# A change to a kernel

A Trainium2 kernel in raw Bass. Each change is traced through the code before it is run; then its result is given, and at the end why.

## The inputs

From the reference program:

~~~python
D_MODEL = 2048
BATCH = 1
SEQ = 256
DEPTH = 2
GRID_W = 64
N_MEM = 256
EPS = 1e-6
RW_HEADS = 16
RW_HEAD = 64
RW_WIDTH = RW_HEADS * RW_HEAD
W_LORA = 64
A_LORA = 64
V_LORA = 32
G_LORA = 160
RW_GN_EPS = 64e-5
AT_HEADS = 16
AT_KV_HEADS = 4
AT_HEAD = 64
AT_Q = AT_HEADS * AT_HEAD
AT_KV = AT_KV_HEADS * AT_HEAD
Q_BLOCK = 128
ROPE_THETA = 10000.0
X_HEADS = 4
X_HEAD = 128
X_WIDTH = X_HEADS * X_HEAD
D_FF = -(-8 * D_MODEL // (3 * 256)) * 256
RW_COLS = 3 * RW_WIDTH + 2 * W_LORA + 2 * A_LORA + G_LORA
AT_COLS = AT_Q + 2 * AT_KV
GATE_COLS = 2 * D_MODEL
IN_COLS = RW_COLS + AT_COLS + GATE_COLS
kernel_name = "bidir_rwkv7_axial_gqa_hybrid"
~~~

The reference program's inputs, by name, type and shape:

~~~text
x: float32 [1, 256, 2048]
mem: float32 [1, 256, 2048]
n_mix_pre: float32 [2, 2048]
n_mix_post: float32 [2, 2048]
n_x_pre: float32 [2, 2048]
n_x_post: float32 [2, 2048]
n_ffn_pre: float32 [2, 2048]
n_ffn_post: float32 [2, 2048]
n_mem: float32 [2, 2048]
w_in: float32 [2, 2048, 9120]
rw_mu_prev: float32 [2, 3488]
rw_mu_next: float32 [2, 3488]
rw_w0: float32 [2, 2, 1024]
rw_w_up: float32 [2, 2, 64, 1024]
rw_a0: float32 [2, 2, 1024]
rw_a_up: float32 [2, 2, 64, 1024]
rw_g_up: float32 [2, 160, 1024]
rw_v0: float32 [1, 1024]
rw_v_down: float32 [1, 1024, 32]
rw_v_up: float32 [1, 32, 1024]
rw_k_k: float32 [2, 1024]
rw_k_a: float32 [2, 1024]
rw_r_k: float32 [2, 16, 64]
rw_ln_w: float32 [2, 1024]
rw_ln_b: float32 [2, 1024]
w_rw_out: float32 [2, 1024, 2048]
at_q_norm: float32 [2, 64]
at_k_norm: float32 [2, 64]
w_at_out: float32 [2, 1024, 2048]
w_o: float32 [2, 2048, 2048]
x_wq: float32 [2, 2048, 512]
x_wkv: float32 [2, 2048, 1024]
x_wo: float32 [2, 512, 2048]
ffn_wg: float32 [2, 2048, 5632]
ffn_wu: float32 [2, 2048, 5632]
ffn_wd: float32 [2, 5632, 2048]
~~~

## The kernel

This version passes the check below. Parts that the changes do not touch are left out, as marked.

~~~python
from contextlib import ExitStack, contextmanager
import numpy as np
import concourse.bass as bass
from concourse import mybir
F32 = mybir.dt.float32
F32R = mybir.dt.float32r
ALU = mybir.AluOpType
ACT = mybir.ActivationFunctionType
AX_X = mybir.AxisListType.X
P = 128
D_MODEL, SEQ, DEPTH, N_MEM = 2048, 256, 2, 256
GRID_W = 64
EPS = 1e-6
# ... lines 14 to 23 left out
D_FF = -(-8 * D_MODEL // (3 * 256)) * 256
# ... lines 25 to 28 left out
TOK = SEQ // P
KD = D_MODEL // P
UNIT = 512
RING = 8
AHEAD = 6
# ... lines 34 to 61 left out
def shape_constants():
# ... lines 63 to 89 left out
    tok = np.arange(SEQ)
    pos = np.stack([tok // GRID_W, tok % GRID_W]).astype(np.float32)
# ... lines 92 to 94 left out
    put("carry", np.broadcast_to((tok % CHUNK != 0).astype(np.float32), (P, SEQ)))
    return out
class Tally:
    def __init__(self, sem, scale=1):
        self.sem, self.count, self.loop, self.scale = sem, 0, None, scale
    def at(self, back=0):
        n = (self.count - back) * self.scale
        return n if self.loop is None else self.loop[0] * (self.loop[1] * self.scale) + n
    def next(self, n=1):
        self.count += n
        return self.at()
# ... lines 106 to 116 left out
def repeat(eng, times, per):
    start = {t: t.count for t in per}
    with eng.Fori(0, times) as i:
        for t, n in per.items():
            t.loop = (i, n)
        yield i
        for t, n in per.items():
            assert t.count - start[t] == n, (t.sem, t.count - start[t], n)
    for t, n in per.items():
        t.loop = None
        t.count = start[t] + times * n
def encoder_kernel(nc, a, out):
    with ExitStack() as ctx:
        def sb(name, shape):
            return ctx.enter_context(nc.sbuf_tensor("sb_" + name, shape, F32))
        def sem(name):
            return ctx.enter_context(nc.semaphore(name))
        with ExitStack() as places:
            ring_parts, opT_parts, arena_parts, streams_parts, y_at_parts = (
                places.enter_context(nc.sbuf_tensor(f"sb_{name}_parts", shape, F32R))
                for name, shape in (("ring", [P, RING, UNIT]), ("opT", [P, KD, SEQ]), ("arena", [P, 14336]),
                                    ("streams", [P, 5, D_MODEL]), ("y_at", [P, PAIRS, SEQ])))
        ring = sb("ring", [P, RING, UNIT])
        opT = sb("opT", [P, KD, SEQ])
        arena = sb("arena", [P, 14336])
        streams = sb("streams", [P, 5, D_MODEL])
        y_at = sb("y_at", [P, PAIRS, SEQ])
        x = streams[:, 1:5:2, :]
        tok_buf = sb("tok_buf", [P, TOK, D_MODEL])
        rows = sb("rows", [P, 2, TOK, UNIT])
# ... lines 147 to 151 left out
        memv = sb("memv", [P, TOK, X_WIDTH])
        const = sb("const", [P, N_CONST])
        cols = sb("cols", [P, DEPTH, N_COLS])
        cols_mix = sb("cols_mix", [P, DEPTH, 28])
        cols_ka = sb("cols_ka", [P, DEPTH, PAIRS])
        vdown = sb("vdown", [P, PAIRS, V_LORA])
        stat = sb("stat", [P, 64])
# ... lines 159 to 170 left out
        v_at = view(3584, TOK, AT_KV)
# ... lines 172 to 191 left out
        tb = tok_buf[:, :, :].rearrange("p a b -> p (a b)")
# ... lines 193 to 224 left out
        prow = view(0, DEPTH, 2, P)
        junk = view(0, D_MODEL)
        gain_row = view(2048, D_MODEL)
# ... lines 228 to 246 left out
        psum = ctx.enter_context(nc.psum_tensor("psum", [P, 8, 512], F32))
        gates = streams[:, 1:5, :].rearrange("p (t b) d -> p t (b d)", t=TOK).rearrange("p t (u n) -> p u t n", n=UNIT)
        acc = psum[:, 0:4, :].rearrange("p (u t) n -> p u t n", t=TOK)
        work = psum[:, 4:8, :]
        gate_acc = psum[:, 6:8, :]
        x_saved = nc.dram_tensor("x_saved", [P, TOK, D_MODEL], F32, kind="Internal").ap()
# ... lines 253 to 265 left out
        s_mem = sem("mem_landed")
        s_mem_free = sem("tok_buf_free_for_mem")
        s_gain = sem("gain_row_landed")
# ... lines 269 to 275 left out
        s_operand = sem("operand_split")
        s_asked = sem("branch_weights_asked_for")
        s_emptied = sem("unit_emptied")
        s_branch = sem("branch_unit_emptied")
        s_gate = sem("gate_unit_emptied")
        s_x_idle = sem("x_idle_from_vector")
        s_x_saved = sem("x_saved_in_dram")
        s_x_back = sem("x_back_in_place")
        s_rows_free = sem("unit_rows_transposed")
        s_full = sem("work_bank_full")
        s_drained = sem("work_bank_drained")
        s_sfull = sem("scan_bank_full")
        s_sdrained = [sem(f"scan_bank{b}_drained") for b in range(SCAN_BANKS)]
        s_pool = sem("pool_result")
        s_for_pool = sem("vector_result_for_pool")
# ... lines 291 to 296 stand in the diff
        s_for_act = sem("vector_result_for_scalar")
        s_from_act = sem("scalar_result_for_vector")
        s_out = sem("output_stored")
        w_in = a["w_in"]
        C_LORA, C_Q = 3 * RW_WIDTH, RW_COLS
        C_KV, C_G = RW_COLS + AT_Q, RW_COLS + AT_COLS
        def slabs_of(w2d, ncols):
            return w2d.rearrange("(s p) (u n) -> u s p n", p=P, n=ncols)
        rows_landed = Tally(s_rows, 16)
        block = ctx.enter_context(nc.Block())
        @block.sync
        def _(sp):
            slab = Tally(s_used)
            sp.dma_start(const[:, :], a["shape_constants"]).then_inc(s_const, 16)
            sp.dma_start(x, a["x"].rearrange("b (t p) d -> p (b t) d", p=P)).then_inc(s_x, 16)
# ... lines 312 to 323 left out
            for l in range(DEPTH):
                mem_w = slabs_of(a["x_wkv"][l], UNIT)
# ... lines 326 to 328 left out
                rkv = slabs_of(w_in[l][:, 0:3 * RW_WIDTH], UNIT)
                with repeat(sp, 3, {slab: 32}) as i:
# ... lines 331 to 334 left out
                lora = slabs_of(w_in[l][:, C_LORA:C_LORA + UNIT], UNIT)
                for s in range(16):
                    load(whole(lora[0, s]))
                qkv = slabs_of(w_in[l][:, C_Q:C_Q + AT_COLS], UNIT)
# ... lines 339 to 341 left out
                gate_w = slabs_of(w_in[l][:, C_G:C_G + 2 * D_MODEL], UNIT)
                wr, wa = slabs_of(a["w_rw_out"][l], UNIT), slabs_of(a["w_at_out"][l], UNIT)
                with repeat(sp, PAIRS, {slab: 16}) as i:
                    for s in range(16):
                        load(whole(gate_w[i, s]))
                with repeat(sp, 4, {slab: 16}) as i:
# ... lines 348 to 351 left out
                wo = slabs_of(a["w_o"][l], UNIT)
                with repeat(sp, 4, {slab: 16}) as i:
                    for s in range(16):
                        load(whole(wo[i, s]))
                xq = slabs_of(a["x_wq"][l], UNIT)
                for s in range(16):
                    load(whole(xq[0, s]))
                xo = slabs_of(a["x_wo"][l], UNIT)
                for u in range(4):
                    for s in range(4):
                        load(whole(xo[u, s]))
                wg, wu = slabs_of(a["ffn_wg"][l], 256), slabs_of(a["ffn_wu"][l], 256)
                t0 = 0
                for tiles in FF_PARTS:
# ... lines 366 to 368 left out
                    with repeat(sp, n // 2, {slab: 32}) as i:
# ... lines 370 to 372 left out
                    wd = slabs_of(a["ffn_wd"][l][t0 * P:(t0 + tiles) * P, :], UNIT)
                    wd_v = wd.rearrange("(i j) s p n -> j i s p n", j=2)
                    with repeat(sp, 2, {slab: 2 * tiles}) as i:
# ... lines 376 to 383 left out
        def _(pool):
            pool.wait_ge(s_rows_zero, 1)
            for l in range(DEPTH):
# ... lines 387 to 422 left out
            landed = Tally(s_lw, 16)
            for_pool = Tally(s_for_pool)
            gain = Tally(s_gain_free)
            for l in range(DEPTH):
                pool.wait_ge(s_mem_free, l + 1)
                pool.dma_start(tok_buf[:, :, :], a["mem"].rearrange("b (t p) d -> p (b t) d", p=P)).then_inc(s_mem, 16)
# ... lines 429 to 432 left out
                with repeat(pool, PAIRS, {landed: n_lw, for_pool: 1}) as i:
# ... lines 434 to 449 left out
                    for d in range(2):
                        for n in (32, 64):
                            in_n = cst(f"in{n}").rearrange("p (h n) -> p h n", h=2).unsqueeze(1).to_broadcast([P, NCH, 2, HEAD])
                            ins = nc.gpsimd.tensor_tensor(OFF[n][:, d].rearrange("p c (h n) -> p c h n", h=2),
                                                          A_c[:, d].unsqueeze(2).to_broadcast([P, NCH, 2, HEAD]), in_n, ALU.mult)
                    ins.then_inc(s_pool, 1)
                for name in ("n_mix_post", "n_x_post", "n_ffn_post"):
                    if name == "n_x_post":
# ... lines 458 to 460 left out
                        pool.dma_start(x, x_saved if l else a["x"].rearrange("b (t p) d -> p (b t) d", p=P)).then_inc(s_x_back, 16)
                    pool.wait_ge(s_gain_free, gain.next())
                    pool.dma_start(gain_row, a[name][l].partition_broadcast(P)).then_inc(s_gain, 16)
        @block.tensor
        def _(pe):
            slab = Tally(s_used)
            split = Tally(s_split)
            ready = Tally(s_operand)
            emptied = Tally(s_emptied)
            branch = Tally(s_branch)
            branch.next(2)
            gate = Tally(s_gate)
            gate.next()
            full = Tally(s_full)
            for_pe = Tally(s_for_pe)
            lw = Tally(s_lw, 16)
            scan = Banks(Tally(s_sfull), s_sdrained)
            scan_before, scan_last, scan_start = None, [None], [0]
            from_act = Tally(s_act_pe)
            exps = Tally(s_exps)
            from_pool = Tally(s_pool)
            def unit(ub, nslab, operand, width=UNIT, wait=True, between=None):
                if wait:
                    if emptied.count >= 2:
                        pe.wait_ge(s_emptied, emptied.at(1))
                    emptied.next()
                for k in range(nslab):
                    slot = slab.count % RING
                    slab.next()
                    pe.wait_ge(s_split, split.next())
                    high, low = operand(k)
                    w_high, w_low = ring_high[:, slot, 0:width], ring_parts[:, slot, 0:width]
                    for tok in range(TOK):
                        c = slice(tok * P, (tok + 1) * P)
                        nc.tensor.matmul(acc[:, ub, tok, 0:width], high[:, c], w_high, start=k == 0, stop=False)
                        nc.tensor.matmul(acc[:, ub, tok, 0:width], high[:, c], w_low, start=False, stop=False)
                        last = nc.tensor.matmul(acc[:, ub, tok, 0:width], low[:, c], w_high, start=False, stop=k == nslab - 1)
                    last.then_inc(s_used, 1)
                    if between and k == nslab // 2 - 1:
                        between()
            def gate_unit():
                pe.wait_ge(s_gate, gate.at())
                gate.next()
                for k in range(KD):
# ... lines 505 to 507 left out
                    for tok in range(TOK):
                        last = nc.tensor.matmul(gate_acc[:, tok, :], opT[:, k, tok * P:(tok + 1) * P], ring[:, slot, :],
                                                start=k == 0, stop=k == KD - 1)
                        if tok == TOK - 1:
                            last.then_inc(s_used, 1)
                        yield
            def settle():
                if emptied.count:
                    pe.wait_ge(s_emptied, emptied.at())
# ... lines 517 to 527 left out
            def transpose_unit(ub, tiles, lag, aligned=False):
                pe.wait_ge(s_emptied, emptied.at(lag))
                for b0 in range(0, len(tiles), 2):
                    def go(bank):
                        for j, w in enumerate(tiles[b0:b0 + 2]):
                            for tok in range(TOK):
                                c0 = (b0 + j) * P
                                last = nc.tensor.transpose(bank[0:w, j * SEQ + tok * P:j * SEQ + (tok + 1) * P],
                                                           rows[:, ub, tok, c0:c0 + w], ident)
                        return last
                    fill(go, aligned and b0 + 2 >= len(tiles))
            def transpose_tok(n_src=TOK):
                for tok in range(TOK):
                    pe.wait_ge(s_for_pe, for_pe.next())
                    for g in range(KD // 4):
                        def go(bank):
                            for j in range(4):
                                k = 4 * g + j
                                last = nc.tensor.transpose(bank[:, j * P:(j + 1) * P], tok_buf[:, tok, k * P:(k + 1) * P], ident)
# ... lines 547 to 577 left out
            for l in range(DEPTH):
# ... lines 579 to 581 left out
            for l in range(DEPTH):
# ... lines 583 to 587 left out
                with repeat(pe, 3, {slab: 32, split: 32, emptied: 2, full: 4}):
# ... lines 589 to 596 left out
                with repeat(pe, 5, {full: 4, for_pe: 2}):
# ... lines 598 to 601 left out
                def scores(g):
                    if g:
                        pe.wait_ge(s_exps, exps.next())
                    for tile in range(2):
                        for h in range(2):
                            r = slice(h * HEAD, (h + 1) * HEAD)
# ... lines 608 to 630 left out
                if l:
                    pe.wait_ge(s_for_pe, for_pe.next())
                    def low(bank):
                        for j in range(PAIRS):
                            last = nc.tensor.matmul(bank[0:V_LORA, 0:SEQ], vdown[:, j, :], v_all[:, j, :],
                                                    start=j == 0, stop=j == PAIRS - 1)
                        return last
                    fill(low, aligned=True)
                pe.wait_ge(s_for_pe, for_pe.next())
                settle()
                with repeat(pe, PAIRS, {scan.tally: PER_PAIR, for_pe: 4, from_act: 2, from_pool: 1, slab: 16, gate: 1, lw: 7 if l else 6}):
# ... lines 642 to 665 left out
                    pe.wait_ge(s_act_pe, from_act.next())
# ... lines 667 to 681 left out
                    pe.wait_ge(s_act_pe, from_act.next())
# ... lines 683 to 772 left out
                    step(KD * TOK)
# ... lines 774 to 782 left out
                with repeat(pe, 4, {slab: 16, split: 16, branch: 2}):
# ... lines 784 to 790 left out
                with repeat(pe, 2, {slab: 32, split: 32, emptied: 2}):
# ... lines 792 to 820 left out
                for tiles in FF_PARTS:
                    settle()
                    for half in range(0, tiles, 8):
                        with repeat(pe, min(8, tiles - half) // 4, {slab: 32, split: 32, emptied: 2, full: 4}):
# ... lines 825 to 828 left out
                    with repeat(pe, 2, {slab: 2 * tiles, split: 2 * tiles, emptied: 2}):
# ... lines 830 to 832 left out
        def _(act):
            slab = Tally(s_used)
            to_split = Tally(None)
            for_act = Tally(s_for_act)
            rows_free = Tally(s_rows_free)
            def high(n):
                for _ in range(n):
# ... lines 840 to 842 left out
                    nc.scalar.activation(ring_high[:, slot, :], ring[:, slot, :], ACT.Copy).then_inc(s_high, 1)
                    to_split.next()
            def operand_high():
                for tok in range(TOK):
                    c = slice(tok * P, (tok + 1) * P)
                    act.wait_ge(s_for_act, for_act.next())
                    nc.scalar.activation(op_high[:, :, c], opT[:, :, c], ACT.Copy).then_inc(s_from_act, 1)
                    from_act.next()
            def unit_rows(ub, nslab, width=UNIT, turned=True, split=None):
                high(nslab if split is None else split)
# ... lines 853 to 856 left out
                act.wait_ge(s_used, slab.next(nslab))
                nc.scalar.activation(rows[:, ub, :, 0:width], acc[:, ub, :, 0:width], ACT.Copy).then_inc(s_emptied, 1)
            def skip(n):
                scan.tally.next(n)
            def sbank(shared=False):
                b, free = scan.now()
                act_bank[0] = b
                if shared:
                    act.wait_ge(s_sdrained[b], free + 1)
                    scan.tally.next()
                else:
                    act.wait_ge(s_sfull, scan.tally.next())
                return psum[:, b, :]
            def sdrain(ins, n=2):
                ins.then_inc(s_sdrained[act_bank[0]], n)
            def turned_pairs(dst, bank):
                src = bank[:, 0:2 * P].rearrange("p (c n) -> p c n", c=2)
                for h in range(2):
                    for odd in range(2):
# ... lines 876 to 889 stand in the diff
                from_act.next()
            def exps(scale, banks, prob):
                act.wait_ge(s_for_act, for_act.next())
                for k in range(8):
                    last = nc.scalar.activation(prob[:, k, :], banks[:, k // 2, (k % 2) * SEQ:(k % 2 + 1) * SEQ], ACT.Exp,
# ... lines 895 to 900 stand in the diff
            for l in range(DEPTH):
                act.wait_ge(s_mem, 16 * (l + 1))
                if l == 0:
                    act.wait_ge(s_x, 16)
                act.wait_ge(s_for_act, for_act.next())
                if l == 0:
                    high(AHEAD)
                rms(tok_buf)
                operand_high()
                unit_rows(0, 16)
                unit_rows(1, 16, turned=False)
                act.wait_ge(s_for_act, for_act.next())
                rms(x)
                operand_high()
                with repeat(act, 3, {slab: 32, to_split: 32, rows_free: 2}):
# ... lines 916 to 920 left out
                unit_rows(1, 16, split=16 - AHEAD)
                with repeat(act, 5, {for_act: 1, from_act: 1}):
                    root(rt_tmp)
                for g in range(AT_KV_HEADS):
                    exps(HEAD ** -0.5, psum[:, 0:4, :], probs[g % 2]).then_inc(s_exps, 1)
                act.wait_ge(s_for_act, for_act.next())
                for d in range(2):
                    r = slice(d * 64, (d + 1) * 64)
                    nc.scalar.activation(lora_in[r, 0, d, :], low_in[r, 0, :], ACT.Tanh)
                nc.scalar.activation(lora_in[:, 2, 0, :], low_in[:, 2, :], ACT.Sigmoid)
                nc.scalar.activation(lora_in[0:32, 2, 1, :], low_in[0:32, 3, :], ACT.Sigmoid).then_inc(s_from_act, 1)
                from_act.next()
                if l:
                    act.wait_ge(s_x_saved, 16 * l)
                with repeat(act, PAIRS, {scan.tally: PER_PAIR, for_act: 5, from_act: 3, slab: 16}) as i:
                    start = scan.tally.count
                    act.wait_ge(s_for_act, for_act.next())
                    if l:
                        nc.scalar.activation(tmp2[:, :], tmp2[:, :], ACT.Sigmoid)
                    nc.scalar.activation(sig, sig, ACT.Sigmoid).then_inc(s_from_act, 1)
                    from_act.next()
                    skip(3 if l else 2)
                    bank = sbank()
                    sdrain(nc.scalar.activation(g_cur[:, :], bank[:, 0:SEQ], ACT.Copy))
# ... lines 945 to 947 left out
                    act.wait_ge(s_for_act, for_act.next())
                    nc.scalar.activation(p_inc, inc, ACT.Exp, scale=-DECAY)
                    nc.scalar.activation(p_inv, inc, ACT.Exp, scale=DECAY)
                    nc.scalar.activation(p_exc, exc, ACT.Exp, scale=-DECAY).then_inc(s_from_act, 1)
                    from_act.next()
                    v_bank = sbank()
                    turned_pairs(Vc[:, :, :].rearrange("p (c k) n -> p c k n", k=2), v_bank)
                    act.wait_ge(s_for_act, for_act.next())
                    for buf, which, src in ((KB, 0, b_side), (KB, 1, E_c), (AR, 0, ar_side[:, 1]), (AR, 1, ar_side[:, 0])):
                        for h in range(2):
                            r = slice(h * HEAD, (h + 1) * HEAD)
                            ins = nc.scalar.activation(buf[r, :, :, which, r], src[r], ACT.Copy)
# ... lines 960 to 962 left out
                    for d in range(2):
                        for c2 in range(0, NCH, 2):
                            bank = sbank()
                            sdrain(nc.scalar.activation(KBt[:, d, c2:c2 + 2].rearrange("p c w n -> p (c w n)"), bank, ACT.Copy))
                    for d in range(2):
                        bank = sbank(shared=True)
                        sdrain(nc.scalar.activation(X2_c[:, :, d], bank.rearrange("p (x c n) -> p x c n", x=2, c=NCH), ACT.Copy), 1)
                    for d in range(2):
                        bank = sbank(shared=True)
                        sdrain(nc.scalar.activation(X_c[:, d].rearrange("p c n -> p (c n)"), bank[:, 256:512], ACT.Copy), 1)
                        skip(1)
                    skip(4)
                    for n in (32, 64):
                        for d in range(2):
                            skip(1)
                            bank = sbank()
                            sdrain(nc.scalar.activation(ET[:, d].rearrange("p c n -> p (c n)"), bank, ACT.Copy))
                        skip(2)
                    for n in range(NCH):
                        bank = sbank()
                        sdrain(nc.scalar.activation(Wc[:, :, :].rearrange("p d n -> p (d n)"), bank[:, 0:P], ACT.Copy))
                        skip(3 if n < NCH - 1 else 2)
                    root(stat[:, 8:12])
                    bank = sbank()
                    turned_pairs(tmp[:, :].rearrange("p (c k n) -> p c k n", k=2, n=CHUNK), bank)
                    skip(PER_PAIR - (scan.tally.count - start))
                    act.wait_ge(s_used, slab.next(16))
                    act.wait_ge(s_for_act, for_act.next())
                    nc.scalar.activation(gates[:, i], gate_acc, ACT.Sigmoid).then_inc(s_gate, 1)
                nc.scalar.activation(op_high[:, 0:PAIRS, :], y_rw, ACT.Copy)
                nc.scalar.activation(op_high[:, PAIRS:2 * PAIRS, :], y_at[:, :, :], ACT.Copy).then_inc(s_from_act, 1)
                from_act.next()
                to_split.next(PAIRS * 16)
                high(AHEAD)
                with repeat(act, 4, {slab: 16, to_split: 16}):
                    high(16)
                    slab.next(16)
                def product(n, nslab, ubs):
# ... lines 1001 to 1013 stand in the diff
                from_act.next()
                act.wait_ge(s_for_act, for_act.next())
                nc.scalar.activation(op_high[:, 0:X_HEADS, :], x_y, ACT.Copy).then_inc(s_from_act, 1)
# ... lines 1017 to 1026 stand in the diff
                        with repeat(act, min(8, tiles - half) // 4, {slab: 32, to_split: 32, rows_free: 2, from_act: 2}):
                            for ub in (1, 0):
                                high(16)
                                act.wait_ge(s_rows_free, rows_free.at(1))
                                rows_free.next()
                                act.wait_ge(s_used, slab.next(16))
                                nc.scalar.activation(rows[:, ub, :, 0:256], acc[:, ub, :, 0:256], ACT.Silu).then_inc(s_from_act, 1)
                                from_act.next()
                    if l == DEPTH - 1 and part == len(FF_PARTS) - 1:
                        high(4 * tiles - AHEAD)
                    else:
                        with repeat(act, 2, {to_split: 2 * tiles}):
                            high(2 * tiles)
# ... lines 1040 to 1045 stand in the diff
            slab = Tally(s_used)
            split = Tally(s_high)
            full = Tally(s_full)
            drained = Tally(s_drained)
            step = Tally(s_dve)
            for_pe = Tally(s_for_pe)
            for_act = Tally(s_for_act)
# ... lines 1053 to 1058 stand in the diff
            dve.sem_inc(s_branch, 2)
            branch.next(2)
            dve_bank = [0]
            for b in range(SCAN_BANKS):
                dve.sem_inc(s_sdrained[b], 2)
            def own(ins):
                ins.then_inc(s_dve, 1)
                dve.wait_ge(s_dve, step.next())
            def to_pe(ins):
                ins.then_inc(s_for_pe, 1)
                for_pe.next()
            def to_act(ins):
                ins.then_inc(s_for_act, 1)
                for_act.next()
            def act_result():
                dve.wait_ge(s_from_act, from_act.next())
# ... lines 1075 to 1092 left out
            def sdrain(ins, n=2, wait=False):
                b = dve_bank[0]
                ins.then_inc(s_sdrained[b], n)
                if wait:
                    own(V.tensor_copy(stat[:, 48:49], stat[:, 0:1]))
            def skipped():
                b, free = scan.now()
                scan.tally.next()
                return b, free + 2
            def shave(q):
                dve.wait_ge(s_sdrained[q[0]], q[1])
            def low(n):
                for _ in range(n):
                    slot = split.count % RING
                    dve.wait_ge(s_high, split.next())
# ... lines 1108 to 1122 stand in the diff
                    for g in range(KD // 4):
                        src = bank().rearrange("p (j n) -> p j n", j=4)
                        dst = opT[:, 4 * g:4 * g + 4, tok * P:(tok + 1) * P]
                        if gains is None:
                            ins = V.tensor_copy(dst, src)
                        else:
                            ins = V.tensor_tensor(dst, src, bc(gains[:, 4 * g:4 * g + 4], P), ALU.mult)
                        drain(ins, wait=g == KD // 4 - 1)
                    nudge_act()
                for tok in range(TOK):
                    c = slice(tok * P, (tok + 1) * P)
# ... lines 1134 to 1147 stand in the diff
            def softmax(scale):
                for _ in range(4):
                    bank()
                scores = work[:, :, :].rearrange("p b (q s) -> p (b q) s", q=2)
                own(V.reduce_max(stat[:, 32:40], scores, AX_X))
                to_act(V.tensor_scalar(stat[:, 16:24], stat[:, 32:40], -scale, None, ALU.mult))
                act_result()
                own(V.reciprocal(stat[:, 40:48], stat[:, 24:32]))
                drain(V.tensor_tensor(prob, prob, bc(stat[:, 40:48], SEQ), ALU.mult), 4)
                for _ in range(4):
                    bank()
                drain(V.tensor_copy(probT, work[:, :, :]), 4)
            own(V.memset(prow, 0.0))
            dve.sem_inc(s_rows_zero, 1)
            own(V.memset(lora_in[:, :, :, :], 0.0))
            dve.wait_ge(s_const, 16)
            for l in range(DEPTH):
# ... lines 1165 to 1167 left out
                own(V.tensor_tensor(cols_mix[:, l, :], colv(l, "rw_mu_prev", 28), colv(l, "rw_mu_next", 28), ALU.add))
                own(V.tensor_scalar(cols_mix[:, l, :], cols_mix[:, l, :], -1.0, 1.0, ALU.mult, ALU.add))
                own(V.tensor_scalar(cols_ka[:, l, :], colv(l, "rw_k_a", PAIRS), -1.0, 1.0, ALU.mult, ALU.add))
            carry = cst("carry")
            for l in range(DEPTH):
# ... lines 1173 to 1176 left out
                nudge_act()
                if l == 0:
                    low(AHEAD)
                norm_rows(tok_buf)
                turned_rows(colv(l, "n_mem", KD))
                low(32)
# ... lines 1183 to 1189 left out
                dve.wait_ge(s_emptied, emptied_now(l, "memv"))
                to_act(V.tensor_copy(memv[:, :, :], rows[:, 1, :, :]))
# ... lines 1192 to 1195 left out
                def shifted(src, t, w, mix, prev, nxt):
                    dst = t
                    own(V.tensor_scalar(dst, src, mix, None, ALU.mult))
                    own(V.scalar_tensor_tensor(dst[:, 1:SEQ], src[:, 0:SEQ - 1], prev, dst[:, 1:SEQ], ALU.mult, ALU.add))
                    return V.scalar_tensor_tensor(dst[:, 0:SEQ - 1], src[:, 1:SEQ], nxt, dst[:, 0:SEQ - 1], ALU.mult, ALU.add)
                with repeat(dve, 3, {full: 4, drained: 4, step: 16, split: 32}) as i:
                    for u in range(2):
                        low((22, 10)[u])
# ... lines 1204 to 1216 left out
                low(22)
# ... lines 1218 to 1228 left out
                for u in range(3):
                    low((16, 16, 4)[u])
# ... lines 1231 to 1240 left out
                own(V.tensor_tensor(opT[:, :, :], opT_parts[:, :, :].bitcast(F32), op_high_f32, ALU.add))
                with repeat(dve, 5, {full: 4, drained: 4, for_pe: 2, for_act: 1, from_act: 1, step: 3}) as i:
# ... lines 1243 to 1246 left out
                    ins = V.tensor_scalar(flat(rt_tmp), src, 1.0 / HEAD, EPS, ALU.mult, ALU.add)
                    to_act(ins)
                    act_result()
                    own(V.reciprocal(flat(rt_tmp), flat(rt_tmp)))
# ... lines 1251 to 1255 left out
                    b2 = lambda t: t.unsqueeze(1).to_broadcast([P, 2, SEQ])
# ... lines 1257 to 1259 left out
                    own(V.tensor_tensor(qk[:, i], qk[:, i], sq_tmp, ALU.add))
# ... lines 1261 to 1267 left out
                def maxima():
                    dve.wait_ge(s_scores, scored.next())
                    own(V.reduce_max(stat[:, 32:40], psum[:, 0:4, :].rearrange("p b (q s) -> p (b q) s", q=2), AX_X))
                    to_act(V.tensor_scalar(stat[:, 16:24], stat[:, 32:40], -HEAD ** -0.5, None, ALU.mult))
                maxima()
                for g in range(AT_KV_HEADS):
                    dve.wait_ge(s_exps, exps.next())
                    own(V.reciprocal(stat[:, 40:48], stat[:, 24:32]))
                    to_pe(V.tensor_tensor(probs[g % 2], probs[g % 2], bc(stat[:, 40:48], SEQ), ALU.mult))
# ... lines 1277 to 1286 left out
                nudge_act()
                for d in range(2):
                    r = slice(d * 64, (d + 1) * 64)
                    own(V.tensor_copy(lora_in[r, 1, d, :], low_in[r, 1, :]))
                own(V.memset(view(0, 4096), 0.0))
                act_result()
# ... lines 1293 to 1295 left out
                with repeat(dve, PAIRS, {scan.tally: PER_PAIR, for_pe: 4, for_act: 5, from_act: 3, step: N_STEP[l]}) as i:
# ... lines 1297 to 1302 left out
                    two = lambda t: t.unsqueeze(1).to_broadcast([P, 2, SEQ])
                    ch = lambda t: t.rearrange("p (c n) -> p c n", c=NCH)
                    for kind, name in enumerate(("rw_w0", "rw_a0")):
                        src = sbank()
                        for d in range(2):
                            ins = V.tensor_scalar(sig[:, 2 * kind + d, :], src[:, d * SEQ:(d + 1) * SEQ], pcol(name, d), None, ALU.add)
# ... lines 1309 to 1312 left out
                    if l:
                        sdrain(V.tensor_scalar(tmp2[:, :], sbank()[:, 0:SEQ], pcol("rw_v0"), None, ALU.add), wait=True)
                    nudge_act()
# ... lines 1316 to 1318 left out
                    act_result()
                    own(V.tensor_tensor_scan(inc[:, 0, :], carry, sig[:, 0, :], 0.0, ALU.mult, ALU.add))
                    own(V.tensor_tensor_scan(p_inc[:, 0, :], carry, sig[:, 1, :], 0.0, ALU.mult, ALU.add))
                    total = ch(p_inc[:, 0, :])[:, :, CHUNK - 1:CHUNK].to_broadcast([P, NCH, CHUNK])
                    own(V.tensor_tensor(ch(exc[:, 1, :]), total, ch(p_inc[:, 0, :]), ALU.subtract))
                    V.tensor_tensor(exc[:, 0, :], inc[:, 0, :], sig[:, 0, :], ALU.subtract)
                    own(V.tensor_tensor(inc[:, 1, :], exc[:, 1, :], sig[:, 1, :], ALU.add))
                    if l:
                        own(V.tensor_tensor(v_cur[:, :], v_first[:, :, :][:, i, :], vT, ALU.subtract))
                        own(V.tensor_tensor(v_cur[:, :], v_cur[:, :], tmp2[:, :], ALU.mult))
                        own(V.tensor_tensor(v_cur[:, :], v_cur[:, :], vT, ALU.add))
# ... lines 1330 to 1332 left out
                    own(V.tensor_scalar(flat(kd), flat(sig[:, 2:4, :]), pcol("rw_k_a"), cols_ka[:, l, :][:, bass.ts(i, 1)], ALU.mult, ALU.add))
                    own(V.tensor_tensor(kd, kd, two(kT), ALU.mult))
                    own(V.tensor_tensor(tmp2[:, :], kd[:, 0, :], kd[:, 1, :], ALU.add))
# ... lines 1336 to 1340 left out
                    own(V.reciprocal(tmp[:, :], tmp[:, :]))
                    own(V.scalar_tensor_tensor(tmp[:, :], p_exc[:, 0, :], -1.0, tmp[:, :], ALU.mult, ALU.mult))
                    nudge_act()
# ... lines 1344 to 1346 left out
                    act_result()
# ... lines 1348 to 1350 left out
                    to_act(V.tensor_tensor(inc, two(rT), p_inc, ALU.mult))
                    pair2 = lambda t: t.unsqueeze(2).to_broadcast([P, t.shape[1], 2, HEAD])
                    halves = lambda t: t.rearrange("p c (h n) -> p c h n", h=2)
                    some = lambda m, k: m.rearrange("p (h n) -> p h n", h=2).unsqueeze(1).to_broadcast([P, k, 2, HEAD])
                    row4 = lambda t, k: t.unsqueeze(1).to_broadcast([P, k, HEAD])
# ... lines 1356 to 1365 left out
                    for d in range(2):
                        ins = V.tensor_tensor(A_c[:, d], src[:, d], row4(before[:, 1 - d], NCH), ALU.mult)
# ... lines 1368 to 1377 left out
                    for d in range(2):
# ... lines 1379 to 1381 left out
                        else:
                            expand(XTA[:, d], XT_c[:, d])
                            to_pe(V.tensor_tensor(eight(E_c), eight(XT_c), row4(cst("ident_head"), 2 * NCH), ALU.add))
# ... lines 1385 to 1389 left out
                    for d in range(2):
                        src = sbank()
                        V.tensor_tensor(E_c[:, d], E_c[:, d], side(src, 0), ALU.add)
                        sdrain(expand(XA[:, d], side(src, 1)), 1)
                        sdrain(expand(XTA[:, d], side(sbank(), 0)))
                    for d in range(2):
                        src = sbank()
                        V.tensor_tensor(E_c[:, d], E_c[:, d], side(src, 0), ALU.add)
                        sdrain(expand(XB[:, d], side(src, 1)))
                    for d in range(2):
                        own(V.tensor_tensor(E_c[:, d], E_c[:, d], side(sbank(), 0), ALU.add))
                        sdrain(expand(EE[:, d], E_c[:, d]))
                    for n in (32, 64):
# ... lines 1403 to 1405 left out
                        for d in range(2):
                            own(V.tensor_tensor(E_c[:, d], E_c[:, d], side(sbank(), 0), ALU.add))
                            sdrain(expand(EE[:, d], E_c[:, d]))
                    for n in range(NCH):
# ... lines 1410 to 1415 left out
                        if n < NCH - 1:
                            if n:
                                own(V.tensor_tensor(flat(St[:, :, :]), flat(St[:, :, :]), src_s[:, 0:P], ALU.add))
# ... lines 1419 to 1423 left out
                        for d, c in enumerate(at):
# ... lines 1425 to 1427 left out
                            else:
                                ins = V.tensor_tensor(Yc[:, c, :], Yc[:, c, :], y, ALU.add)
                        sdrain(ins, wait=n > 0)
                    own(V.reduce_sum(stat[:, 12:16], Yc[:, :, :], AX_X))
                    own(V.tensor_scalar(stat[:, 12:16], stat[:, 12:16], 1.0 / HEAD, None, ALU.mult))
                    own(V.tensor_tensor(Yc[:, :, :], Yc[:, :, :], bc(stat[:, 12:16], HEAD), ALU.subtract))
                    own(V.tensor_tensor(ch(p_inv[:, 0, :]), Yc[:, :, :], Yc[:, :, :], ALU.mult))
                    own(V.reduce_sum(stat[:, 12:16], ch(p_inv[:, 0, :]), AX_X))
                    to_act(V.tensor_scalar(stat[:, 8:12], stat[:, 12:16], 1.0 / HEAD, GN_EPS, ALU.mult, ALU.add))
                    act_result()
                    own(V.reciprocal(stat[:, 12:16], stat[:, 8:12]))
                    to_pe(V.tensor_tensor(Yc[:, :, :], Yc[:, :, :], bc(stat[:, 12:16], HEAD), ALU.mult))
                    shave(skipped())
                    shave(g_ready)
                    own(V.tensor_scalar(tmp[:, :], tmp[:, :], pcol("rw_ln_w"), pcol("rw_ln_b"), ALU.mult, ALU.add))
                    own(V.tensor_tensor(tmp[:, :], tmp[:, :], kT, ALU.add))
                    own(V.tensor_tensor(y_rw[:, i, :], tmp[:, :], g_cur[:, :], ALU.mult))
                    nudge_act()
# ... lines 1446 to 1451 left out
                act_result()
                V.tensor_tensor(tiles8(streams_parts[:, 0, :]), y_rw, op_high_f32[:, 0:PAIRS, :], ALU.subtract)
                V.tensor_tensor(y_at_parts[:, :, :], y_at[:, :, :], op_high_f32[:, PAIRS:2 * PAIRS, :], ALU.subtract).then_inc(s_operand, 1)
                low(AHEAD)
                slab.count = slab_now(l, "gates")
                with repeat(dve, 4, {slab: 16, split: 16, branch: 2, step: 1}) as i:
                    tb_i = tok_buf[:, :, :].rearrange("p t (i n) -> p i t n", i=4)[:, i]
                    gate_a, gate_b = gates[:, 0:4][:, i], gates[:, 4:8][:, i]
                    low(8)
                    dve.wait_ge(s_used, slab.next(8))
                    V.tensor_tensor(tb_i, acc[:, 0], gate_a, ALU.mult).then_inc(s_branch, 1)
                    branch.next()
                    low(8)
                    dve.wait_ge(s_used, slab.next(8))
                    V.tensor_tensor(gate_b, acc[:, 1], gate_b, ALU.mult).then_inc(s_branch, 1)
                    dve.wait_ge(s_branch, branch.next())
                    own(V.tensor_tensor(tb_i, tb_i, gate_b, ALU.add))
                dve.sem_inc(s_x_idle, 1)
                for tok in range(TOK):
# ... lines 1471 to 1480 stand in the diff
                for b in range(2):
                    src = bank().rearrange("p (j n) -> p j n", j=2)
                    if b:
                        V.tensor_copy(x_q[:, 2:3, :], src[:, 0:1, :]).then_inc(s_rows_free, 1)
                        drain(V.tensor_copy(x_q[:, 3:4, :], src[:, 1:2, :]), aligned=True)
                    else:
                        drain(V.tensor_copy(x_q[:, 0:2, :], src))
                dve.sem_inc(s_gain_free, 1)
                softmax(X_HEAD ** -0.5)
                for b2 in range(2):
                    drain(V.tensor_copy(x_y[:, 2 * b2:2 * b2 + 2, :], bank().rearrange("p (j n) -> p j n", j=2)), aligned=b2 == 1, wait=b2 == 1)
# ... lines 1492 to 1500 stand in the diff
                slab.count = slab_now(l, "ffn")
                for part, tiles in enumerate(FF_PARTS):
                    for half in range(0, tiles, 8):
                        b = half // 8
                        quads = lambda t: t.rearrange("p (i j t) n -> p j i t n", j=2, t=2)
                        with repeat(dve, min(8, tiles - half) // 4, {slab: 32, split: 32, full: 4, drained: 4, from_act: 2, step: 2}) as i:
                            for j, ub in enumerate((1, 0)):
                                low((16, 10)[j])
                                act_result()
                                slab.next(16)
                                V.tensor_tensor(rows[:, ub, :, 0:256], acc[:, ub, :, 256:512], rows[:, ub, :, 0:256], ALU.mult).then_inc(s_emptied, 1)
                                if j == 0:
                                    low(6)
                                src = bank().rearrange("p (t n) -> p t n", t=2)
                                own(V.tensor_copy(quads(hid_high[b])[:, j][:, i], src))
                                dve.sem_inc(s_rows_free, 1)
                                drain(V.tensor_tensor(quads(hid_low[b])[:, j][:, i], src, quads(hid_high_f32[b])[:, j][:, i], ALU.subtract), aligned=j == 1)
                    def down(i, ahead=0):
                        for j, ub in enumerate((1, 0)):
                            low(tiles - (ahead if j else 0))
                            dve.wait_ge(s_used, slab.next(tiles))
                            c = tok_buf[:, :, :].rearrange("p t (i j n) -> p j i t n", i=2, j=2)[:, j][:, i]
                            if part == 0:
                                V.tensor_copy(c, acc[:, ub]).then_inc(s_emptied, 1)
                            else:
                                V.tensor_tensor(c, c, acc[:, ub], ALU.add).then_inc(s_emptied, 1)
                    if l == DEPTH - 1 and part == len(FF_PARTS) - 1:
                        down(0)
                        down(1, AHEAD)
                    else:
                        with repeat(dve, 2, {slab: 2 * tiles, split: 2 * tiles, step: 0}) as i:
# ... lines 1532 to 1538 stand in the diff
    before = {"z": 192, "gates": 192 + 128, "ffn": 192 + 128 + 64 + 64 + 16 + 16}[where]
    return l * SLABS + before
SLABS = 192 + 128 + 64 + 64 + 16 + 16 + 16 * 22 + 4 * sum(FF_PARTS)
UNITS = 2 + 10 + 4 + 1 + 4 + 22 + 4 * len(FF_PARTS)
def emptied_now(l, where):
    n = {"memv": 2, "wo": 16, "xo": 21, "end": UNITS}[where]
    return l * UNITS + n
_INS = ["x", "mem", "n_mix_pre", "n_mix_post", "n_x_pre", "n_x_post", "n_ffn_pre", "n_ffn_post", "n_mem", "w_in",
        "rw_mu_prev", "rw_mu_next", "rw_w0", "rw_w_up", "rw_a0", "rw_a_up", "rw_g_up", "rw_v0", "rw_v_down", "rw_v_up",
        "rw_k_k", "rw_k_a", "rw_r_k", "rw_ln_w", "rw_ln_b", "w_rw_out", "at_q_norm", "at_k_norm", "w_at_out", "w_o",
        "x_wq", "x_wkv", "x_wo", "ffn_wg", "ffn_wu", "ffn_wd"]
def kernel(**inputs):
    import numpy as _np
    import concourse.bacc as _bacc
    from concourse import mybir as _mybir
    from concourse.bass_utils import run_bass_kernel_spmd as _run
# ... lines 1555 to 1561 left out
    out = nc.dram_tensor("out_0_dram", (1, SEQ, D_MODEL), _mybir.dt.float32, kind="ExternalOutput").ap()
# ... lines 1563 to 1565 left out
~~~

## The check

Each version is built for the chip and then run in the instruction-level simulator with its race detector on. The run must end, and the outputs must be finite and agree with the reference within bounds. A version can fail by a data race, a semaphore race, a deadlock, NaN or inf, wrong values, a read of memory that it has not written, or a refusal by the build. The simulator fills memory that was never written with NaN and refuses most reads of bytes that still belong to an earlier tile. The race detector takes semaphore waits and drains, with what follows from them, as order. Queue order serves between TensorE's matmuls and transposes, except in the row-tile case below; on another engine it does not order a compute instruction's write after an earlier compute instruction's read, whatever the distance. It also counts as data races, when nothing orders them, two engines on one PSUM bank and 32-partition quadrant, reads included; two matmuls from different row tiles of one tiling mode into one bank and quadrant; and two Pool instructions in which different Q7 cores both read or both write the same 16 partitions, the cores being counted from each operand's start partition. A wait on an engine's compute instruction covers its earlier compute instructions. Most reads of SBUF or PSUM bytes last written under another tensor's name are refused, padding included.

## Change 1, to the kernel above

~~~diff
--- before.py
+++ after.py
@@ -291,6 +291,8 @@
         s_act_pe = sem("scalar_result_for_tensor")
         s_scores = sem("group_scores_full")
         s_exps = sem("group_scores_exponentiated")
+        s_squared = sem("unit_squared")
+        s_x_tile = sem("x_tile_updated")
         s_act = sem("scalar_step")
         s_dve = sem("vector_step")
         s_for_pe = sem("vector_result_for_tensor")
@@ -876,14 +878,13 @@
                         ins = nc.scalar.activation(dst[h * HEAD:(h + 1) * HEAD, :, odd, :],
                                                    src[odd * HEAD:(odd + 1) * HEAD, :, h * HEAD:(h + 1) * HEAD], ACT.Copy)
                 sdrain(ins)
-            def rms(src):
+            def rms(src, updated=False):
                 for tok in range(TOK):
+                    if updated:
+                        act.wait_ge(s_x_tile, x_tile.next())
                     nc.scalar.activation(junk, src[:, tok, :], ACT.Square, accum_out=stat[:, tok:tok + 1]).then_inc(s_from_act, 1)
-                    if tok == 0:
-                        act.wait_ge(s_from_act, from_act.next())
-                    else:
-                        from_act.next()
-                root(stat[:, 2:4])
+                    from_act.next()
+                    root(stat[:, 2 + tok:3 + tok])
             def root(v):
                 act.wait_ge(s_for_act, for_act.next())
                 nc.scalar.activation(v, v, ACT.Sqrt).then_inc(s_from_act, 1)
@@ -895,6 +896,7 @@
                                                 bias=stat[:, 16 + k:17 + k], scale=scale, accum_out=stat[:, 24 + k:25 + k])
                 return last
             from_act = Tally(s_from_act)
+            x_tile = Tally(s_x_tile)
             scan = Banks(Tally(s_sfull), s_sdrained)
             act_bank = [0]
             act.sem_inc(s_gate, 1)
@@ -1001,13 +1003,14 @@
                     for j in range(n):
                         high(nslab)
                         act.wait_ge(s_used, slab.next(nslab))
-                        nc.scalar.activation(tok_buf[:, :, j * UNIT:(j + 1) * UNIT], acc[:, ubs[j]], ACT.Copy).then_inc(s_emptied, 1)
+                        for tok in range(TOK):
+                            ins = nc.scalar.activation(junk[:, (2 * j + tok) % 4 * UNIT:((2 * j + tok) % 4 + 1) * UNIT], acc[:, ubs[j], tok], ACT.Square,
+                                                       accum_out=stat[:, 52 + 4 * tok + j:53 + 4 * tok + j])
+                        ins.then_inc(s_squared, 1)
                 operand_high()
                 product(4, 16, (0, 1, 0, 1))
-                act.wait_ge(s_emptied, emptied_now(l, "wo"))
-                rms(tok_buf)
-                act.wait_ge(s_for_act, for_act.next())
-                rms(x)
+                root(stat[:, 2:4])
+                rms(x, updated=True)
                 operand_high()
                 unit_rows(0, 16, split=16 - AHEAD)
                 exps(X_HEAD ** -0.5, work, prob).then_inc(s_from_act, 1)
@@ -1017,10 +1020,8 @@
                 from_act.next()
                 high(AHEAD)
                 product(4, 4, (1, 0, 1, 0))
-                act.wait_ge(s_emptied, emptied_now(l, "xo"))
-                rms(tok_buf)
-                act.wait_ge(s_for_act, for_act.next())
-                rms(x)
+                root(stat[:, 2:4])
+                rms(x, updated=True)
                 operand_high()
                 for part, tiles in enumerate(FF_PARTS):
                     for half in range(0, tiles, 8):
@@ -1040,6 +1041,7 @@
                     slab.next(4 * tiles)
                 act.wait_ge(s_for_act, for_act.next())
                 rms(tok_buf)
+                x_tile.next(2)
         @block.vector
         def _(dve):
             V = nc.vector
@@ -1053,6 +1055,7 @@
             from_act = Tally(s_from_act)
             gain = Tally(s_gain, 16)
             scored = Tally(s_scores)
+            squared = Tally(s_squared)
             exps = Tally(s_exps)
             scan = Banks(Tally(s_sfull), s_sdrained)
             branch = Tally(s_branch)
@@ -1108,15 +1111,16 @@
                     V.tensor_tensor(ring_parts[:, slot, :], ring[:, slot, :], ring_high_f32[:, slot, :], ALU.subtract).then_inc(s_split, 1)
             def bc(ap, n):
                 return ap.unsqueeze(2).to_broadcast([ap.shape[0], ap.shape[1], n])
-            def rms_scale():
+            def rms_scale(tok, n=1, squared=True):
+                v = lambda c: stat[:, c + tok:c + tok + n]
+                if squared:
+                    act_result()
+                to_act(V.tensor_scalar(v(2), v(0), 1.0 / D_MODEL, EPS, ALU.mult, ALU.add))
                 act_result()
-                act_result()
-                to_act(V.tensor_scalar(stat[:, 2:4], stat[:, 0:2], 1.0 / D_MODEL, EPS, ALU.mult, ALU.add))
-                act_result()
-                own(V.reciprocal(stat[:, 4:6], stat[:, 2:4]))
+                own(V.reciprocal(v(4), v(2)))
             def norm_rows(src):
-                rms_scale()
                 for tok in range(TOK):
+                    rms_scale(tok)
                     to_pe(V.tensor_scalar(tok_buf[:, tok, :], src[:, tok, :], stat[:, 4 + tok:5 + tok], None, ALU.mult))
             def turned_rows(gains=None):
                 for tok in range(TOK):
@@ -1134,14 +1138,27 @@
                     act_result()
                     ins = V.tensor_tensor(opT_parts[:, :, c], opT[:, :, c], op_high_f32[:, :, c], ALU.subtract)
                 ins.then_inc(s_operand, 1)
-            def post_norm(name):
-                rms_scale()
-                if name == "n_mix_post":
-                    dve.wait_ge(s_x_back, 16 * (l + 1))
+            def units_by_gains(nslab, ubs):
+                dve.wait_ge(s_gain, gain.next())
+                for j in range(4):
+                    low(nslab)
+                    dve.wait_ge(s_squared, squared.next())
+                    c = slice(j * UNIT, (j + 1) * UNIT)
+                    V.tensor_tensor(tok_buf[:, :, c], acc[:, ubs[j]], gain_row[:, c].unsqueeze(1).to_broadcast([P, TOK, UNIT]),
+                                    ALU.mult).then_inc(s_emptied, 1)
+            def post_norm():
+                own(V.reduce_sum(stat[:, 0:2], stat[:, 52:60].rearrange("p (t j) -> p t j", t=TOK), AX_X))
+                rms_scale(0, TOK, squared=False)
+                for tok in range(TOK):
+                    V.scalar_tensor_tensor(x[:, tok, :], tok_buf[:, tok, :], stat[:, 4 + tok:5 + tok], x[:, tok, :],
+                                           ALU.mult, ALU.add).then_inc(s_x_tile, 1)
+            def post_norm_rows():
                 dve.wait_ge(s_gain, gain.next())
                 for tok in range(TOK):
+                    rms_scale(tok)
                     own(V.scalar_tensor_tensor(tok_buf[:, tok, :], tok_buf[:, tok, :], stat[:, 4 + tok:5 + tok], gain_row, ALU.mult, ALU.mult))
-                    own(V.tensor_tensor(x[:, tok, :], x[:, tok, :], tok_buf[:, tok, :], ALU.add))
+                    ins = V.tensor_tensor(x[:, tok, :], x[:, tok, :], tok_buf[:, tok, :], ALU.add)
+                    ins.then_inc(s_x_tile, 1)
             def nudge_act():
                 dve.sem_inc(s_for_act, 1)
                 for_act.next()
@@ -1471,10 +1488,9 @@
                     dve.sem_inc(s_for_pe, 1)
                     for_pe.next()
                 turned_rows()
-                with repeat(dve, 2, {split: 32}):
-                    low(32)
-                post_norm("n_mix_post")
-                nudge_act()
+                units_by_gains(16, (0, 1, 0, 1))
+                dve.wait_ge(s_x_back, 16 * (l + 1))
+                post_norm()
                 norm_rows(x)
                 turned_rows(colv(l, "n_x_pre", KD))
                 low(16 - AHEAD)
@@ -1492,9 +1508,9 @@
                 nudge_act()
                 act_result()
                 V.tensor_tensor(xy_low, x_y, op_high_f32[:, 0:X_HEADS, :], ALU.subtract).then_inc(s_operand, 1)
-                low(AHEAD + 16)
-                post_norm("n_x_post")
-                nudge_act()
+                low(AHEAD)
+                units_by_gains(4, (1, 0, 1, 0))
+                post_norm()
                 norm_rows(x)
                 turned_rows(colv(l, "n_ffn_pre", KD))
                 dve.sem_inc(s_gain_free, 1)
@@ -1532,7 +1548,8 @@
                             down(i)
                 dve.wait_ge(s_emptied, emptied_now(l, "end"))
                 nudge_act()
-                post_norm("n_ffn_post")
+                post_norm_rows()
+            dve.wait_ge(s_x_tile, 6 * DEPTH)
             dve.sem_inc(s_out, 1)
 N_STEP = {0: 36, 1: 38}
 def slab_now(l, where):
~~~

### Trace

1. Hunks in order.
 - Two new semaphores, `s_squared` and `s_x_tile`.
 - `rms`: one Square then one Sqrt per token tile, with an optional `s_x_tile` wait. The self-wait on `s_from_act` goes. Touches `junk` and `stat[0:4]`.
 - ScalarE tallies: `x_tile` added.
 - `product`: no copy to `tok_buf`; Squares of PSUM banks 0-3 into quarters of `junk`, sums in `stat[52:60]`, increments `s_squared`. The two `rms(tok_buf)` calls become `root(stat[2:4])`.
 - End of layer: `x_tile.next(2)`.
 - VectorE: `rms_scale` per tile; `units_by_gains`, `post_norm`, `post_norm_rows`. Two `nudge_act` calls go, `low` calls are regrouped, and one wait on `s_x_tile` is added before `s_out`.

2. Does `junk` in `product` meet itself? (2j+tok)%4 gives quarters 0,1 for j=0; 2,3 for j=1; 0,1 for j=2; 2,3 for j=3. The j=2 write needs the j=0 write finished. The j=0 Square increments `s_squared`; VectorE waits for it and its multiply increments `s_emptied`; PE waits `emptied.at(1)`, which with base+2 units counted is base+1, the j=0 unit; ScalarE then waits `s_used` for unit j=2. The chain is complete. The same holds for j=3 after j=1.

3. PSUM: ScalarE reads the two banks of a unit, then increments on tok 1; that wait covers tok 0 as well. VectorE reads the banks only after `s_squared`, and PE overwrites them only after VectorE's `s_emptied`. No two engines share a bank. Each Square reads one 512-column bank; the multiply has a single PSUM input, `acc[:, ubs[j]]`, with `gain_row` from SBUF. Both are legal operands. Columns 52 to 59 lie inside `stat` (64 wide); no printed line uses them otherwise.

4. Counts of `s_for_act` and `s_from_act`. In `rms`, ScalarE gives Square, waits, Sqrt, per tile: 4 increments and 2 waits. `norm_rows` calls `rms_scale` twice: 4 `act_result` and 2 `to_act`. In `post_norm`, `squared=False` leaves one `to_act` and one `act_result`, against one `root(stat[2:4])`. The removed `nudge_act` pairs with the removed `act.wait_ge(s_for_act, ...)`. At layer end the nudge stays on both sides. Balanced.

5. Removed self-wait in `rms`: the tile 1 Square rewrites `junk`. Between stands `root(stat[2:3])`, whose wait needs VectorE's `to_act`, which follows `act_result` on the tile 0 Square. The order survives. The first `rms` after `product` is ordered by `root(stat[2:4])`, since VectorE had waited for all four `s_squared`.

6. Splits and deadlock. VectorE's `low(32)` twice becomes four of 16: 64. `low(AHEAD + 16)` becomes 6 plus four of 4: 22. Can VectorE block PE? For unit 2 PE needs unit 0 emptied; VectorE does that before `low` of unit 1. ScalarE squares unit 1 before `high` of unit 2, so VectorE is not asked for splits that cannot arrive. The wait on `s_gain` is now earlier. For n_x_post the release stands before `softmax`, and for n_mix_post no release stands between `turned_rows()` and the old `post_norm`, so it came before. Pool's gain load does not depend on the product. No cycle.

7. `s_emptied` keeps four increments per product, now VectorE's; ScalarE's next one follows `s_x_tile`, itself after VectorE's multiplies. No foreign increment can satisfy a wait.

8. `post_norm`: `own(V.reduce_sum(...))` waits for VectorE and so covers the multiplies into `tok_buf` and their reads of `gain_row`. The two x updates are not owned, but increment `s_x_tile`. ScalarE's Square of x tile 0 waits for the first, tile 1 for the second, and `norm_rows` reads x and overwrites `tok_buf[:, tok]` only after `act_result` on that Square. Per layer the increments are 2+2+2 = 6; ScalarE waits for 4 and skips 2, so layer 1 starts at 7. That closes.

9. Whether `junk` (arena 0-2047) covers a live operand during the xo product depends on where `xy_low` lies; that line is left out. The gain load beside it and the earlier `rms` calls show the region in use as scratch, no more.

10. `post_norm_rows`, tile 0: `own` on the scaled row, then `ins = V.tensor_tensor(x[:, tok, :], x[:, tok, :], tok_buf[:, tok, :], ALU.add)` with `s_x_tile`. For tile 0 the following `rms_scale(1)` has `own(V.reciprocal...)`, which covers it. For tile 1 nothing follows in the function. The earlier form was `own(...)`, a wait for completion.

11. What comes after tile 1 of layer 0? The loop returns to layer 1. Pool there has `pool.wait_ge(s_mem_free, l + 1)` and a DMA that writes all of `tok_buf`. The second increment of `s_mem_free` can only stand between `post_norm_rows()` and the printed `nudge_act()`, since ScalarE waits `s_mem` before its Squares and VectorE's `norm_rows(tok_buf)` needs those. Those four lines are left out, and the diff does not change them.

12. If that increment is a bare `dve.sem_inc`, as for `s_x_idle`, `s_gain_free` and `s_rows_zero`, is it completion? The PSUM page of the Trainium skill says a semaphore increment on a sequencer instruction may fire while the earlier engine instruction is in flight. The kernel's habit agrees: `own(V.memset(prow, 0.0))` before `s_rows_zero`, `own` before `s_x_idle`, and this change itself adds `dve.wait_ge(s_x_tile, 6 * DEPTH)` before the bare `s_out` increment. That new wait stands outside the layer loop; at the end of layer 0 there is no wait for 6.

13. The consequence: the last add of layer 0 reads `tok_buf[:, 1, :]` while Pool's load of `mem` for layer 1 may write it, with nothing between. The old `own` was the order. ScalarE's chain does not help, because its `x_tile.next(2)` only counts and Pool waits on `s_mem_free` alone. A completion wait or an explicit drain hidden in the four lines, or an increment attached to a later VectorE compute instruction, would close this; the old `own` made none of them necessary.

14. x itself in layer 1: ScalarE's `rms(x)` comes after later `own` waits of `norm_rows(tok_buf)`, which cover the add. The output store is guarded by the new final wait.

15. Weighing: junk quarters, PSUM banks, tallies and splits close. The one open access is the unowned last add of layer 0 against the memory load into `tok_buf`. The forecast is a data race there, with doubt because the line that increments `s_mem_free` is left out.

Verdict before the run: it fails with a data race (chance of passing: 36 in 100).

### Result

The version failed with a data race.

~~~text
RaceCondition: Single-core race (core 0)
WRITE(sb_tok_buf) without proper synchronization with prior op READ(sb_tok_buf) which is DVE instruction #2217, but this WRITE is only synchronized with DVE instructions through #2216. The current op is SDMA packets on SWDGE queue 0 (qPoolDynamic) engines 0,1,2,3,4,5,6,7,8,9,10,11,12,13,14,15 (#105 on engine 0).
Prior Instruction I-22804 : DVE TensorTensor wait:S[vector_step]>=425 out=[dt.float32@sb_streams_set+6144:[[10240, 128], [1, 2048]]] in=[dt.float32@sb_streams_set+6144:[[10240, 128], [1, 2048]], dt.float32@sb_tok_buf_set+2048:[[4096, 128], [1, 2048]]] op=AluOpType.add  update:S[x_tile_updated]++1
Current Instruction I-5224 :  PL DMACopy wait:S[tok_buf_free_for_mem]>=2 out=[dt.float32@sb_tok_buf_set:[[4096, 128], [2048, 2], [1, 2048]]] in=[dt.float32@in_mem_dram_set:[[2048, 128], [262144, 2], [1, 2048]]] queue=qPoolDynamic mode=Copy oob_is_err=True cce_op=AluOpType.bypass single_packet=False ant_dge_precooked=False  update:S[mem_landed]+=16
~~~

## Trying a fix

Steps 10 to 13 found it: DVE #2217 is layer 0's unowned tile 1 add, reading `sb_tok_buf_set+2048`; the load I-5224 waits only for `tok_buf_free_for_mem` at 2, ordered through #2216. The completion wait after `post_norm_rows()` must run in every layer, before the next release.

~~~diff
--- before.py
+++ after.py
@@ -1550,5 +1550,5 @@
                 nudge_act()
                 post_norm_rows()
-            dve.wait_ge(s_x_tile, 6 * DEPTH)
+                dve.wait_ge(s_x_tile, 6 * (l + 1))
             dve.sem_inc(s_out, 1)
 N_STEP = {0: 36, 1: 38}
~~~

The add raises `s_x_tile` to 6 on completion, so VectorE passes the layer 0 wait only after its read of `tok_buf`, and later increments follow that wait. Layer 1 still waits for 12 before `s_out`. All six increments are VectorE's own, already issued, so no deadlock arises, and `s_dve` counts stay the same. The remaining risk is a fault in layer 1 that the race hid, though its code mostly repeats layer 0. Chance of passing: 88 in 100.

The patched version passed the check.

The pass confirms that the wait inside the layer loop removes the reported race and shows no second fault in the simulator; the patched version was not run on a chip. It cures the fault: VectorE now passes the end of each layer only when its sixth `s_x_tile` increment has landed. What it gives up is running on past the last add of layer 0. The rest of the change stays. The try's "later increments follow that wait" rests on the place of the second `s_mem_free` increment, whose line is left out; the pass bears it out.

## Why change 1 failed

The deciding rule, from the message and the PSUM page of the Trainium skill: program order alone does not make a bare increment a completion signal. In the passing kernel `own(...)` around the last add gave the order. The sixth increment is attached to that add, so the moved wait gives it again.

A chip could read newly loaded bytes in that add: the skill gives about 2.3 µs for such an fp32 operation and about 1 µs to the first SWDGE byte. Not run there.

The trace in hindsight. Steps 10 to 13 decided it, and the reported pair is the one they named. Steps 11 and 12 rested on left-out lines, namely where the second `s_mem_free` increment stands and whether it is bare; step 11's printed reason bounds only how late it may come. The message settles both as far as needed: the wait covers the instruction before the add and not the add. Step 9 left the place of `xy_low` open; the pass of the patched version, which differs only in the moved wait, shows no fault there in the simulator.

To carry over. When an owned last access in a loop body is changed to one that only increments a semaphore, look for who reuses that buffer on the next trip and check that the reuse is ordered after the completion of that access on every trip: by a completion wait or an explicit drain inside the loop before the buffer is released, or by a release attached to that access or to a later compute instruction of its engine. A wait after the loop does not serve.
